# A change to a kernel

A Trainium2 kernel in Tile for eight cores. Each change is traced through the code before it is run; then its result is given, and at the end why.

## The inputs

From the reference program:

~~~python
D_MODEL = 1024
BATCH = 1
SEQ = 512
DEPTH = 1
DA_HEADS = 8
DA_DK = 64
DA_DV = 2 * DA_DK
Q_BLOCK = 128
ML_HEADS = 4
ML_DK = 128
ML_DV = 256
ML_CHUNK = 128
CONV_K = 4
PEER_HEADS = 8
PEER_TOPK = 16
N_KEYS = 128
N_EXPERTS = N_KEYS * N_KEYS
PEER_DKEY = 128
PEER_CHUNK = 128
DA_QK_W = DA_HEADS * 2 * DA_DK
DA_V_W = DA_HEADS * DA_DV
ML_QK_W = ML_HEADS * ML_DK
ML_V_W = ML_HEADS * ML_DV
IN_SIZES = (DA_QK_W, DA_QK_W, DA_V_W, ML_QK_W, ML_QK_W, ML_V_W, ML_V_W,
            ML_HEADS, ML_HEADS, D_MODEL, D_MODEL)
IN_W = sum(IN_SIZES)
ALPHA = (2 * DEPTH) ** 0.25
BETA = (8 * DEPTH) ** -0.25
LN_EPS = 1e-5
kernel_name = "hybrid_diffattn_mlstm_peer_deepnorm_adaln"
~~~

The reference program's inputs, by name, type and shape, before any split over the cores:

~~~text
x: bfloat16 [1, 512, 1024]
c: bfloat16 [1, 1024]
w_ada: bfloat16 [1, 1024, 6144]
b_ada: bfloat16 [1, 6144]
w_in: bfloat16 [1, 1024, 8200]
b_if: bfloat16 [1, 2, 4]
conv_w: bfloat16 [1, 4, 1024]
conv_b: bfloat16 [1, 1024]
da_lambda: bfloat16 [1, 4, 64]
da_subln_g: bfloat16 [1, 128]
ml_norm_g: bfloat16 [1, 1024]
w_br_attn: bfloat16 [1, 1024, 1024]
w_br_mlstm: bfloat16 [1, 1024, 1024]
w_out: bfloat16 [1, 1024, 1024]
ln1_g: bfloat16 [1, 1024]
ln1_b: bfloat16 [1, 1024]
peer_wq: bfloat16 [1, 1024, 1024]
peer_keys: bfloat16 [1, 2, 128, 64]
peer_u: bfloat16 [1, 16384, 1024]
peer_v: bfloat16 [1, 16384, 1024]
ln2_g: bfloat16 [1, 1024]
ln2_b: bfloat16 [1, 1024]
~~~

## The kernel

This version passes the check below. Parts that the changes do not touch are left out, as marked.

~~~python
import math
import numpy as np
import ml_dtypes
import concourse.bass as bass
from concourse import mybir
F32 = mybir.dt.float32
BF = mybir.dt.bfloat16
U32 = mybir.dt.uint32
A = mybir.ActivationFunctionType
O = mybir.AluOpType
X = mybir.AxisListType.X
DBG = None
WARM = 10
WARM2 = 9
U0 = 0
T = 512
D = 1024
G8 = [list(range(8))]
AX = ("core_a", "core_b", "hbm")
ALPHA = 2.0 ** 0.25
EPS = 1e-5
NEG = -1.0e30
OFF = dict(daq=0, dak=1024, dav=2048, mlq=3072, mlk=3584, mlv=4096, mlo=5120,
           mli=6144, mlf=6148, ga=6152, gm=7176)
def input_shard_spec():
    return {
        "peer_u": (None, AX, None),
        "peer_v": (None, AX, None),
    }
# ... lines 30 to 43 left out
CAND = [(0, 16), (1, 8), (2, 5), (3, 4), (4, 3), (5, 2), (6, 2), (7, 2)] + [(j, 1) for j in range(8, 16)]
def kernel(tc, ins, outs):
    nc = tc.nc
    V, S, P, PE = nc.vector, nc.scalar, nc.gpsimd, nc.tensor
    out = outs[0]
    def dump(name, ap):
        if DBG is None:
            return
        t = nc.dram_tensor("dbg_" + name, list(ap.shape), ap.dtype)
        nc.sync.dma_start(t[tuple(slice(None) for _ in ap.shape)], ap)
        DBG["dbg_" + name] = 1
# ... lines 55 to 61 left out
    ORD = mybir.DependencyInfo(mybir.DependencyClass.NoSync, mybir.DependencyReason.SCHED_ONLY)
    mm_i = [0]
    SYNC = mybir.DependencyInfo(mybir.DependencyClass.Sync, mybir.DependencyReason.DATA)
    bulk = []
    def load(dst, src, lag=4):
        d = nc.sync.dma_start(out=dst, in_=src)
        if len(bulk) >= lag:
            tc.add_manual_dep(d.ins, bulk[-lag].ins.name, SYNC, reason="bound the queue")
        bulk.append(d)
    def small(dst, src):
        nc.sync.dma_start(out=dst, in_=src)
    def evac(dst, src):
        mm_i[0] += 1
        if mm_i[0] % 2:
            S.copy(dst, src)
        else:
            V.tensor_copy(dst, src)
    cur = {}
    def open_cc(dsts):
        cur["ctx"] = tc.collective(replica_groups=G8, shared_outs=dsts, sems=len(dsts))
        cur["cc"] = cur["ctx"].__enter__()
        cur["sems"] = list(cur["cc"].sems)
    def close_cc():
        cur["ctx"].__exit__(None, None, None)
    def gather(dst, src, pat="R p f -> S p R f"):
        cc, recv = cur["cc"], cur["sems"].pop(0)
        inc = cc.remote_dma_broadcast_einops(dst, src, remote_sem=recv, repeat=pat)
        cc.wait_inc(recv, inc, acquire=[dst])
    def a2a(dst, src, pat="R P S F -> S P R F"):
        cc, recv = cur["cc"], cur["sems"].pop(0)
        inc = cc.remote_dma_broadcast_einops(dst, src, remote_sem=recv, rearrange=pat)
        cc.wait_inc(recv, inc, acquire=[dst])
    with (
        tc.sbuf_pool(name="keep", bufs=1) as kp,
# ... lines 96 to 99 left out
        tc.tile_pool(name="drm", bufs=1, space=bass.MemoryType.DRAM) as drm,
    ):
        def mm_t(bf=False):
            return psm.tile([128, 1024], BF, name="mm") if bf else psm.tile([128, 512], F32, name="mm")
        def tr_t():
            return pst.tile([128, 1024], BF, name="tr")
        def sm_t():
            return pss.tile([128, 512], F32, name="sm")
        cb = kp.tile([128, 384], BF, name="cb")
        cf = kp.tile([128, 512], F32, name="cf")
        cint = kp.tile([128, 178], U32, name="cint")
        cvec = kp.tile([128, 8], BF, name="cvec")
        onesb = kp.tile([1, 512], BF, name="onesb")
        negb = kp.tile([1, 128], BF, name="negb")
        onesf = kp.tile([128, 128], F32, name="onesf")
        mhalf = kp.tile([128, 8], F32, name="mhalf")
# ... lines 116 to 119 left out
        ones2 = kp.tile([2, 1], BF, name="ones2")
# ... lines 121 to 123 left out
        eps2 = kp.tile([1, 2], F32, name="eps2")
        V.memset(eps2[:, 0:1], 0.0)
        V.memset(eps2[:, 1:2], EPS)
        ident, maskN, maskT = (cb[:, i * 128:(i + 1) * 128] for i in range(3))
        identf, triu, pairf, quadf = (cf[:, i * 128:(i + 1) * 128] for i in range(4))
        iota7 = cint[:, 0:128]
        code50 = cint[:, 128:178]
        xres = kp.tile([128, 512], BF, name="xres")
        lnr = kp.tile([128, 2, 512], BF, name="lnr")
        lnq = kp.tile([128, 2, 256], BF, name="lnq")
        kn = kp.tile([128, 2, 64], BF, name="kn")
        uT = kp.tile([128, 4, 8, 512], BF, name="uT")
        def u_load(g, lag=2):
            d = nc.sync.dma_start_transpose(out=uT[:, g], in_=ins["peer_u"][0, g * 512:(g + 1) * 512, :])
            tc.add_manual_dep(d.ins, bulk[-lag].ins.name, SYNC, reason="bound the queue")
            bulk.append(d)
        def warm(n):
            wps = mm_t()
            for _ in range(n):
                PE.matmul(wps[:, 0:384], lhsT=ident, rhs=cb[:, 0:384], start=True, stop=True)
        def rsqrt(dst, src):
            P.tensor_tensor(dst, src, mhalf[0:src.shape[0], 0:src.shape[1]], op=O.pow)
        with tc.sbuf_pool(name="ph1", bufs=1) as p1, tc.sbuf_pool(name="ph1b", bufs=2) as p1b:
            wada_src = ins["w_ada"][0].rearrange("(p k) n -> p k n", p=128)
            xs = p1.tile([128, 4, D], BF, name="xs")
            def load_x(tb):
                nc.sync.dma_start(out=xs[:, tb], in_=ins["x"][0, tb * 128:(tb + 1) * 128, :])
            load_x(0)
            load_x(1)
            wada1 = p1.tile([128, 8, 256], BF, name="wada1")
            nc.sync.dma_start(out=wada1[:], in_=wada_src[:, :, bass.ds(pid * 256, 256)])
            bada = p1.tile([6, 128], BF, name="bada")
# ... lines 156 to 160 left out
            wn_ = p1.tile([128, 2, D], BF, name="wn")
            wnb = p1.tile([128, 8, 2], BF, name="wnb")
            wn = wn_[:].rearrange("p a d -> p (a d)").rearrange("p (k c) -> p k c", k=8)
            wt = {}
            def load_w(nm, idx):
                wt[nm] = p1.tile([128, 8, 128], BF, name="w_" + nm)
                load(wt[nm][:], win[:, :, bass.ds(idx * 128 + OFF[nm], 128)], 3)
# ... lines 168 to 173 left out
            cwr = p1.tile([4, 256], BF, name="cwr")
            small(cwr[:, 0:128], ins["conv_w"][0, :, bass.ds(head * 128, 128)])
            small(cwr[:, 128:256], ins["conv_w"][0, :, bass.ds(head * 128 + 512, 128)])
            cbr = p1.tile([1, 256], BF, name="cbr")
            small(cbr[:, 0:128], ins["conv_b"][:, bass.ds(head * 128, 128)])
            small(cbr[:, 128:256], ins["conv_b"][:, bass.ds(head * 128 + 512, 128)])
            bif = p1.tile([128, 2], BF, name="bif")
# ... lines 181 to 186 left out
            lamt = p1.tile([128, 256], BF, name="lamt")
            small(lamt[:], ins["da_lambda"][0].rearrange("a b -> (a b)").partition_broadcast(128))
            grow = p1.tile([2, 128], BF, name="grow")
# ... lines 190 to 192 left out
            cf32 = p1.tile([128, 8], F32, name="cf32")
            th = p1.tile([128, 8], F32, name="cth")
# ... lines 195 to 198 left out
            shl = p1.tile([128, 8, 2], BF, name="shl")
            V.tensor_copy(shl[:, :, 0], th[:])
            V.tensor_sub(shl[:, :, 1], th[:], shl[:, :, 0])
            mods = {nm: kp.tile([128, 8, nj], F32, name=nm) for nm, nj in [("mod1", 2), ("mod2", 4)]}
            yaall = kp.tile([128, 8, 64], BF, name="yaall")
            ymall = kp.tile([128, 8, 128], BF, name="ymall")
            gall = kp.tile([128, 8, 2, 64], BF, name="gall")
            gall_f = gall[:].rearrange("p r a t -> p r (a t)")
            open_cc([mods["mod1"][:]])
            def ada(w, nj, j0, nm):
# ... lines 209 to 214 left out
                modc = p1.tile([128, nj], F32, name=nm + "c")
# ... lines 216 to 224 left out
            sc1p = kp.tile([128, 8], F32, name="sc1p")
            V.tensor_scalar_add(sc1p[:], mod1[:, 8:16], 1.0)
            xh = xs
            acc3 = p1.tile([128, 2], F32, name="acc3")
            sq3 = p1b.tile([128, D], BF, name="p0")
            ag4 = p1.tile([128, 4, 2], F32, name="ag4")
            rs4 = p1.tile([128, 4], F32, name="rs4")
            for tb in range(3):
                st = p1b.tile([128, 2, 6], F32, name="st")
# ... lines 234 to 248 left out
            hT = p1.tile([128, 8, T], BF, name="hT")
# ... lines 250 to 266 left out
            wada2 = p1.tile([128, 8, 512], BF, name="xs")
            for hh in range(2):
                load(wada2[:, hh * 4:(hh + 1) * 4], wada_src[:, hh * 4:(hh + 1) * 4, bass.ds(pid * 512 + 2048, 512)])
            wg = p1.tile([128, 8, 256], BF, name="wg")
# ... lines 271 to 286 left out
            def load_d(nm, every=0):
                wD[nm] = w16p.tile([128, 8, D], BF, name="w16")
                src = ins[nm][0].rearrange("(k p) n -> p k n", p=128)
                for hh in range(8):
                    load(wD[nm][:, hh:hh + 1], src[:, hh:hh + 1])
                    if every and smalls:
                        small(*smalls.pop(0))
            load_d("w_br_attn")
            load_d("w_br_mlstm")
            load_d("w_out", 1)
            def zT(nm):
                ps = mm_t()
                for k in range(8):
                    PE.matmul(ps[:], lhsT=wt[nm][:, k, :], rhs=hT[:, k, :], start=(k == 0), stop=(k == 7))
                return ps
            z_sched = tc.manual_schedule(engines={mybir.EngineType.PE, mybir.EngineType.Pool})
            z_sched.__enter__()
            gif = p1.tile([128, 4, 2], F32, name="gif")
            gps = sm_t()
            mlq_ps = mm_t()
            for k in range(8):
                for tb in range(4):
# ... lines 309 to 311 left out
            biff = p1.tile([128, 2], F32, name="biff")
            V.tensor_copy(biff[:], bif[:])
            V.tensor_tensor(gif[:], gif[:], biff[:].unsqueeze(1).to_broadcast([128, 4, 2]), op=O.add)
            gi, gf = gif[:, :, 0], gif[:, :, 1]
            ab = p1.tile([128, 4], F32, name="ab")
# ... lines 317 to 319 left out
            lf = p1.tile([128, 4], F32, name="lf")
            V.scalar_tensor_tensor(lf[:], gf, 0.0, ab[:], op0=O.min, op1=O.subtract)
            ex = p1.tile([128, 4], F32, name="ex")
# ... lines 323 to 325 left out
            for nm in ["mlq", "mlk"]:
                ps = mlq_ps if nm == "mlq" else zT(nm)
                pre = pre_[nm] = p1.tile([128, 515], BF, name="pre_" + nm)
                V.memset(pre[:, 0:3], 0.0)
                S.copy(pre[:, 3:515], ps[:])
            cw_ps = mm_t()
            for i in range(2):
                PE.matmul(cw_ps[:, i * 5:i * 5 + 4], lhsT=cwr[:, i * 128:(i + 1) * 128], rhs=ident[0:4, 0:4], start=True, stop=True)
                PE.matmul(cw_ps[:, i * 5 + 4:i * 5 + 5], lhsT=cbr[:, i * 128:(i + 1) * 128], rhs=ident[0:1, 0:1], start=True, stop=True)
            cwc = p1.tile([128, 10], F32, name="cwc")
            V.tensor_copy(cwc[:], cw_ps[:, 0:10])
            def conv(nm, ci):
                pre = pre_[nm]
                cv = p1.tile([128, 512], F32, name="cv") if ci else p1b.tile([128, 512], F32, name="p0")
                c = lambda j: cwc[:, ci * 5 + j:ci * 5 + j + 1]
                if ci == 0:
                    V.tensor_scalar(cv[:], pre[:, 0:512], c(0), c(4), op0=O.mult, op1=O.add)
                    for j in range(1, 4):
                        V.scalar_tensor_tensor(cv[:], pre[:, j:j + 512], c(j), cv[:], op0=O.mult, op1=O.add)
                else:
                    P.tensor_scalar(cv[:], pre[:, 0:512], c(0), c(4), op0=O.mult, op1=O.add)
                    for j in range(1, 4):
                        cj = p1.tile([128, 512], F32, name="cj")
                        P.tensor_scalar_mul(cj[:], pre[:, j:j + 512], c(j))
                        P.tensor_tensor(cv[:], cv[:], cj[:], op=O.add)
                return cv
            def silu(nm, cv):
                tq = p1b.tile([128, 512], F32, name="p1")
                S.activation(tq[:], cv[:], A.Tanh, scale=0.5)
                qkT[nm] = p1.tile([128, 512], BF, name="T_" + nm)
                V.scalar_tensor_tensor(qkT[nm][:], tq[:], 1.0, cv[:], op0=O.add, op1=O.mult)
            cvk = conv("mlk", 1)
            cvq = conv("mlq", 0)
            qT = p1.tile([128, 512], BF, name="qT")
            kT = p1.tile([128, 512], BF, name="kT")
            ps = zT("daq")
            S.mul(qT[:], ps[:], 0.125)
            ps = zT("dak")
            S.copy(kT[:], ps[:])
            cum = sm_t()
            PE.matmul(cum[:, 0:4], lhsT=triu, rhs=lf[:], start=True, stop=False)
            PE.matmul(cum[:, 0:4], lhsT=onesf[:], rhs=ex[:], start=False, stop=True)
            cc_ = p1.tile([128, 4], F32, name="cc_")
            V.tensor_sub(cc_[:], gi, cum[:, 0:4])
            bsb = p1.tile([128, 4], F32, name="bsb")
            V.tensor_sub(bsb[:], gi, cc_[:])
            yaT = p1.tile([128, 8, 64], BF, name="yaT")
            ymT = p1.tile([128, 8, 128], BF, name="ymT")
            P.memset(ymT[:, :, 64:128], 0.0)
            ssq = p1.tile([128, 8], F32, name="ssq")
            s0s = p1.tile([128, 4], F32, name="s0s")
            def scores(qb):
                n = 128 * (qb + 1)
                pr, sm1 = [], None
                for m in range(2):
                    sc = mm_t()
                    PE.matmul(sc[:, 0:n], lhsT=qT[m * 64:(m + 1) * 64, qb * 128:(qb + 1) * 128], rhs=kT[m * 64:(m + 1) * 64, 0:n], start=True, stop=False)
                    PE.matmul(sc[:, n - 128:n], lhsT=ident, rhs=maskN, start=False, stop=True)
                    mx = p1b.tile([128, 1], F32, name=f"mx{m}")
                    V.tensor_reduce(mx[:], sc[:, 0:n], axis=X, op=O.max, negate=True)
                    p = p1b.tile([128, 512], F32, name=f"p{m}")
                    if m == 0:
                        acc = s0s[:, qb:qb + 1]
                    else:
                        sm1 = p1b.tile([128, 1], F32, name="sm1")
                        acc = sm1[:]
                    S.activation(p[:, 0:n], sc[:, 0:n], A.Exp, bias=mx[:], accum_out=acc)
                    pr.append(p)
                return pr, sm1
            a_ins = {}
            def attend_a(qb, pr, sm1):
                n = 128 * (qb + 1)
                V.reciprocal(sm1[:], sm1[:])
                V.tensor_scalar(sm1[:], sm1[:], s0s[:, qb:qb + 1], nlam[:], op0=O.mult, op1=O.mult)
                a = p1b.tile([128, 512], BF, name="a")
                a_ins[qb] = V.scalar_tensor_tensor(a[:, 0:n], pr[1][:, 0:n], sm1[:], pr[0][:, 0:n], op0=O.mult, op1=O.add)
                return a
            def attend_t(qb, a):
                n = 128 * (qb + 1)
                tp = tr_t()
                for kb in range(qb + 1):
                    PE.transpose(tp[:, kb * 128:(kb + 1) * 128], a[:, kb * 128:(kb + 1) * 128], ident)
                aT = p1.tile([128, n], BF, name=f"aT{qb}")
                S.copy(aT[:, 0:n], tp[:, 0:n])
                return aT
            def attend_v(qb, aT):
                for kb in range(qb + 1):
                    PE.matmul(oda[:, qb * 128:(qb + 1) * 128], lhsT=aT[:, kb * 128:(kb + 1) * 128], rhs=vda[:, kb, :], start=(kb == 0), stop=(kb == qb))
            def attend_sq(qb):
                junk = p1b.tile([128, 128], BF, name="junk")
                S.activation(junk[:, 0:128], oda[:, qb * 128:(qb + 1) * 128], A.Square, accum_out=ssq[:, qb:qb + 1])
            vml = p1.tile([128, 4, 129], BF, name="vml")
            vda = p1.tile([128, 4, 128], BF, name="vda")
            V.memset(vml[:, :, 128:129], 1.0)
            def values(tb):
                ps = mm_t()
                for k in range(8):
                    PE.matmul(ps[:, 0:256], lhsT=hT[:, k, tb * 128:(tb + 1) * 128], rhs=wn[:, k, :], start=(k == 0), stop=(k == 7))
                S.copy(vml[:, tb, 0:128], ps[:, 0:128])
                S.copy(vda[:, tb, :], ps[:, 128:256])
            chl = p1.tile([128, 2, 4], BF, name="chl")
            V.tensor_copy(chl[:, 0], cc_[:])
            V.tensor_sub(chl[:, 1], cc_[:], chl[:, 0])
            crow = sm_t()
            for tb in range(4):
                for hl in range(2):
                    PE.matmul(crow[0:1, tb * 128:(tb + 1) * 128], lhsT=chl[:, hl, tb:tb + 1], rhs=ident, start=(hl == 0), stop=(hl == 1))
            lp = p1.tile([128, 2], F32, name="lp")
            ljunk = p1.tile([128, 2, 64], F32, name="ljunk")
# ... lines 435 to 437 left out
            nlam = p1.tile([128, 1], F32, name="nlam")
            lpe = p1.tile([128, 2], F32, name="lpe")
# ... lines 440 to 442 left out
            crs = p1b.tile([128, 512], F32, name="p0")[0:1]
            S.copy(crs[:], crow[0:1, :])
            Mr = p1.tile([1, 512], F32, name="Mr")
            V.tensor_tensor_scan(Mr[:], crs[:], crs[:], 0.0, op0=O.max, op1=O.max)
            Mhl = p1.tile([1, 2, 512], BF, name="Mhl")
# ... lines 448 to 456 left out
            to = p1.tile([128, 512], BF, name="to")
            sgo = p1.tile([128, 512], BF, name="sgo")
# ... lines 459 to 463 left out
            for tb in range(4):
                for hl in range(2):
                    PE.matmul(emp[:, tb:tb + 1], lhsT=Mhl[:, hl, tb * 128:(tb + 1) * 128], rhs=onesb[0:1, 0:1], start=(hl == 0), stop=(hl == 1))
            emt = p1.tile([128, 4], F32, name="emt")
            V.tensor_add(emt[:], bsb[:], emp[:, 0:4])
            S.activation(emt[:], emt[:], A.Exp, scale=-1.0)
            bps = mm_t()
            for hl in range(2):
                PE.matmul(bps[:], lhsT=negb[:], rhs=Mhl[:, hl, :], start=(hl == 0), stop=(hl == 1))
            PT = p1.tile([128, 4, 512], BF, name="PT")
            Es = []
            for j in range(4):
                n = 512 - 128 * j
                E = p1.tile([128, n], F32, name=f"E{j}")
                S.activation(E[:], bps[:, j * 128:512], A.Exp, bias=cc_[:, j:j + 1])
                P.affine_select(out=E[:, 0:128], in_=E[:, 0:128], pattern=[[1, 128]], compare_op=O.is_ge, fill=0.0, base=0, channel_multiplier=-1)
                Es.append(E)
            def pt_block(j):
                n = 512 - 128 * j
                sp = mm_t()
                PE.matmul(sp[:, 0:n], lhsT=qkT["mlk"][:, j * 128:(j + 1) * 128], rhs=qkT["mlq"][:, j * 128:512], start=True, stop=True)
                pti = V.scalar_tensor_tensor(PT[:, j, j * 128:512], sp[:, 0:n], 0.25 * 128 ** -0.5, Es[j][:], op0=O.mult, op1=O.mult)
                if j == 1:
                    tc.add_manual_dep(pti.ins, a_ins[3].ins.name, ORD, reason="vector order")
            values(2)
            gates = p1.tile([128, 8, 2, 64], BF, name="gates")
            def gate_z(i):
                ps = mm_t()
                for k in range(8):
                    PE.matmul(ps[:], lhsT=wg[:, k, i * 128:(i + 1) * 128], rhs=hT[:, k, :], start=(k == 0), stop=(k == 7))
                S.activation(gates[:, :, i, :], ps[:].rearrange("p (s t) -> p s t", s=8), A.Tanh, scale=0.5)
# ... lines 495 to 501 left out
            gml = p1.tile([128, 2], F32, name="gml")
            gmp = emp
            PE.matmul(gmp[:, 8:10], lhsT=grow[:], rhs=ident[0:2, 0:2], start=True, stop=True)
            V.tensor_scalar_mul(gml[:, 0:1], gmp[:, 8:9], 0.5)
            V.tensor_scalar_mul(gml[:, 1:2], gmp[:, 9:10], 0.8)
# ... lines 507 to 513 left out
            nq = p1.tile([128, 4], F32, name="nq")
            def num(tb):
                nu = mm_t()
                for j in range(tb + 1):
                    PE.matmul(nu[:, 0:129], lhsT=PT[:, j, tb * 128:(tb + 1) * 128], rhs=vml[:, j, :], start=(j == 0), stop=(j == tb))
                nums.append(nu)
                junk = p1b.tile([128, 128], BF, name="junk")
                S.activation(junk[:, 0:128], nu[:, 0:128], A.Square, accum_out=ssq[:, 4 + tb:5 + tb])
                V.tensor_copy(nq[:, tb:tb + 1], nu[:, 128:129])
                yb = p1.tile([128, 128], BF, name=f"yb{tb}")
                V.tensor_copy(yb[:], nu[:, 0:128])
                ybs.append(yb)
            def den():
                V.scalar_tensor_tensor(nq[:], nq[:], -1.0, nq[:], op0=O.mult, op1=O.max)
                V.tensor_max(nq[:], nq[:], emt[:])
                V.scalar_tensor_tensor(nq[:], nq[:], 0.5 * EPS, nq[:], op0=O.mult, op1=O.mult)
                V.scalar_tensor_tensor(nq[:], ssq[:, 4:8], 1.0 / 256, nq[:], op0=O.mult, op1=O.add)
                V.tensor_copy(dhl[:, 0], nq[:])
                V.tensor_sub(dhl[:, 1], nq[:], dhl[:, 0])
            dhl = p1.tile([128, 2, 4], BF, name="dhl")
# ... lines 534 to 540 left out
                attend_v(qb, aT[qb])
            for qb in range(4):
                attend_sq(qb)
            sa = p1.tile([128, 4], F32, name="sa")
            V.scalar_tensor_tensor(s0s[:], s0s[:], EPS, s0s[:], op0=O.mult, op1=O.mult)
            V.scalar_tensor_tensor(sa[:], ssq[:, 0:4], 1.0 / 128, s0s[:], op0=O.mult, op1=O.add)
            rsqrt(sa[:], sa[:])
            for tb in range(4):
                PE.transpose(tpm[:, tb * 128:(tb + 1) * 128], ybs[tb][:], ident)
            V.tensor_mul(ymT[:, :, 0:64], tpm[:, 0:512].rearrange("p (s t) -> p s t", s=8), sgo[:].rearrange("p (s t) -> p s t", s=8))
            dn = mm_t()
            for tb in range(4):
                PE.matmul(dn[0:2, tb * 128:(tb + 1) * 128], lhsT=dhl[:, :, tb], rhs=ident, start=True, stop=True)
            S.copy(ymT[0:2, :, 64:128], dn[0:2, :].rearrange("p (s t) -> p s t", s=8))
            a2a(ymall[:], ymT[:])
            m2hl = p1.tile([128, 2, 32], BF, name="m2hl")
            V.tensor_copy(m2hl[:, 0], mod2)
            V.tensor_sub(m2hl[:, 1], mod2, m2hl[:, 0])
            rows = kp.tile([128, 3, 512], F32, name="rows")
            gt2q = kp.tile([128, 256], F32, name="gt2q")
            def mod_row(q):
                rp = mm_t()
                for dh in range(2):
                    for j in range(4):
                        for hl in range(2):
                            c = q * 8 + dh * 4 + j
                            PE.matmul(rp[dh * 64:(dh + 1) * 64, j * 128:(j + 1) * 128], lhsT=m2hl[:, hl, c:c + 1].to_broadcast([128, 64]), rhs=ident,
                                      start=(hl == 0), stop=(hl == 1))
                S.activation(rows[:, q, :], rp[:], A.Identity, scale=(0.5 if q == 0 else 1.0), bias=(1.0 if q == 2 else 0.0))
            tp = tr_t()
            for qb in range(4):
                yb = p1.tile([128, 128], BF, name=f"ya{qb}")
                V.tensor_scalar_mul(yb[:], oda[:, qb * 128:(qb + 1) * 128], sa[:, qb:qb + 1])
                PE.transpose(tp[:, qb * 128:(qb + 1) * 128], yb[:], ident)
            V.tensor_scalar_mul(yaT[:].rearrange("p s t -> p (s t)"), tp[:, 0:512], gml[:, 1:2])
            a2a(yaall[:], yaT[:])
            mod_row(0)
            close_cc()
            ymv = ymall[:].rearrange("p (a b) c -> p a b c", b=2)
            rp = sm_t()
            for r in range(8):
                PE.matmul(rp[0:64, r // 2:r // 2 + 1], lhsT=ymall[0:2, r, 64:128], rhs=ones2[:], start=(r % 2 == 0), stop=(r % 2 == 1))
            rn = kp.tile([64, 4], F32, name="rn")
            V.tensor_copy(rn[:], rp[0:64, 0:4])
            rsqrt(rn[:], rn[:])
            rhl = kp.tile([64, 2, 4], BF, name="rhl")
            V.tensor_copy(rhl[:, 0], rn[:])
            V.tensor_sub(rhl[:, 1], rn[:], rhl[:, 0])
            load_d("peer_wq", 1)
            u_load(3, 4)
            mod_row(1)
            mod_row(2)
            rp = mm_t()
            for dq in range(4):
                for j in range(2):
                    for hl in range(2):
                        c = 24 + dq * 2 + j
                        PE.matmul(rp[dq * 32:(dq + 1) * 32, j * 128:(j + 1) * 128], lhsT=m2hl[:, hl, c:c + 1].to_broadcast([128, 32]), rhs=ident,
                                  start=(hl == 0), stop=(hl == 1), tile_position=(0, dq * 32))
            S.copy(gt2q[:], rp[:, 0:256])
            rb = mm_t()
            for h in range(4):
                for hl in range(2):
                    PE.matmul(rb[:, h * 64:(h + 1) * 64], lhsT=rhl[:, hl, h:h + 1].to_broadcast([64, 128]), rhs=ident[0:64, 0:64], start=(hl == 0), stop=(hl == 1))
            ymn = kp.tile([128, 8, 64], BF, name="ymn")
            V.tensor_tensor(ymn[:].rearrange("p (a b) t -> p a b t", b=2), ymv[:, :, :, 0:64],
                            rb[:, 0:256].rearrange("p (a t) -> p a t", a=4).unsqueeze(2).to_broadcast([128, 4, 2, 64]), op=O.mult)
        with tc.sbuf_pool(name="ph2b", bufs=4, reuse_waits="tile") as p2b, tc.sbuf_pool(name="ph2", bufs=1, reuse_waits="tile") as p2:
            def proj(w, act):
                ps = mm_t()
                for j in range(8):
                    for r in range(8):
                        PE.matmul(ps[:, j * 64:(j + 1) * 64], lhsT=w[:, r, j * 128:(j + 1) * 128], rhs=act[:, r, :], start=(r == 0), stop=(r == 7))
                return ps
            gate4 = gall[:].rearrange("p (a g) b t -> p a g b t", g=2)
            pa = proj(wD["w_br_attn"], yaall)
            ya_ = p2.tile([128, 8, 64], F32, name="ya_")
            V.scalar_tensor_tensor(ya_[:].rearrange("p (a b) t -> p a b t", b=2), gate4[:, :, 0], 1.0, pa[:].rearrange("p (a b t) -> p a b t", a=4, b=2), op0=O.add, op1=O.mult)
            ym_ = p2.tile([128, 8, 64], F32, name="ym_")
            yT = p2.tile([128, 8, 64], BF, name="yT")
            for jh in range(2):
                js = slice(jh * 4, jh * 4 + 4)
                pm = mm_t()
                for j in range(4):
                    for r in range(8):
                        PE.matmul(pm[:, j * 64:(j + 1) * 64], lhsT=wD["w_br_mlstm"][:, r, (jh * 4 + j) * 128:(jh * 4 + j + 1) * 128], rhs=ymn[:, r, :], start=(r == 0), stop=(r == 7))
                ymi = V.scalar_tensor_tensor(ym_[:, js].rearrange("p (a b) t -> p a b t", b=2), gate4[:, jh * 2:jh * 2 + 2, 1], 1.0, pm[:, 0:256].rearrange("p (a b t) -> p a b t", a=2, b=2), op0=O.add, op1=O.mult)
                if jh:
                    tc.add_manual_dep(ymi.ins, yti.ins.name, SYNC, reason="order")
                yti = V.tensor_add(yT[:, js], ya_[:, js], ym_[:, js])
            po = mm_t()
            for kh in range(2):
                for dh in range(2):
                    for k in range(kh * 4, kh * 4 + 4):
                        PE.matmul(po[dh * 64:(dh + 1) * 64, :], lhsT=yT[:, k, :], rhs=wD["w_out"][:, k, dh * 512:(dh + 1) * 512], start=(k == 0), stop=(k == 7))
            scr = p2.tile([128, 512], F32, name="scr")
            def lnorm(dst, src, nm, g, b, fill=0, avg=pairf, st=None):
                if st is None:
                    st = p2.tile([128, 6], F32, name=nm + "st")
                    V.bn_stats(st[:], src)
                ag = p2.tile([128, 2], F32, name=nm + "ag")
                V.bn_aggr(ag[:], st[:])
                V.scalar_tensor_tensor(ag[:, 1:2], ag[:, 0:1], ag[:, 0:1], ag[:, 1:2], op0=O.mult, op1=O.add)
                pp = sm_t()
                warm(fill)
                PE.matmul(pp[:, 0:2], lhsT=onesf[0:1, :], rhs=eps2[:], start=True, stop=False)
                PE.matmul(pp[:, 0:2], lhsT=avg, rhs=ag[:], start=False, stop=True)
                mu = p2.tile([128, 2], F32, name=nm + "mu")
                V.tensor_copy(mu[:], pp[:, 0:2])
                var = p2.tile([128, 1], F32, name=nm + "var")
                V.scalar_tensor_tensor(var[:], mu[:, 0:1], mu[:, 0:1], mu[:, 1:2], op0=O.mult, op1=O.subtract, reverse1=True)
                rsqrt(var[:], var[:])
                sc = scr[:, 0:src.shape[1]]
                V.scalar_tensor_tensor(sc, src, mu[:, 0:1], g, op0=O.subtract, op1=O.mult)
                V.scalar_tensor_tensor(dst, sc, var[:], b, op0=O.mult, op1=O.add)
            keysT = p2.tile([128, 128], BF, name="keysT")
            tp = tr_t()
            PE.transpose(tp[:, 0:128], kn[:].rearrange("n a d -> n (a d)"), ident)
            V.tensor_copy(keysT[:], tp[:, 0:128])
            u1 = p2.tile([128, 512], F32, name="u1")
            V.tensor_mul(u1[:], po[:], rows[:, 0, :])
            V.scalar_tensor_tensor(u1[:], xres[:], ALPHA, u1[:], op0=O.mult, op1=O.add)
            x1 = p2.tile([128, 512], F32, name="x1")
            lnorm(x1[:], u1[:], "l1", lnr[:, 0, :], lnr[:, 1, :], 10)
            x1q = p2.tile([128, 2, 256], F32, name="x1q")
            for h in range(2):
                for dq in range(4):
                    small(x1q[dq * 32:(dq + 1) * 32, h, :], x1[(dq // 2) * 64 + h * 32:(dq // 2) * 64 + h * 32 + 32, (dq % 2) * 256:(dq % 2 + 1) * 256])
            h2 = p2.tile([128, 512], BF, name="h2")
            lnorm(h2[:], x1[:], "l2", rows[:, 2, :], rows[:, 1, :], 12)
            warm(WARM2)
            tp = tr_t()
            for j in range(4):
                PE.transpose(tp[:, j * 128:(j + 1) * 128], h2[:, j * 128:(j + 1) * 128], ident)
            h2T = p2.tile([128, 4, 2, 64], BF, name="h2T")
            h2t = p2.tile([128, 2, 8, 256], BF, name="h2all")
            h2all = [h2t[:, i] for i in range(2)]
            gsend = [w16p.tile([128, 8, 16, 64], BF, name="w16")[:].rearrange("p s e t -> p (s e t)").rearrange("p (h s e t) -> p h s e t", h=2, s=8, e=16)][0]
            grecv = [w16p.tile([128, 8, 16, 64], BF, name="w16")[:].rearrange("p s e t -> p (s e t)").rearrange("p (h s e t) -> p h s e t", h=2, s=8, e=16)][0]
            open_cc([h2all[0], h2all[1]] + [grecv[:, h].rearrange("p r e t -> p r (e t)") for h in range(2)])
            for i in range(2):
                (V.tensor_copy, S.copy)[i](h2T[:, 2 * i:2 * i + 2].rearrange("p j d t -> p (j d t)"), tp[:, i * 256:(i + 1) * 256])
                gather(h2all[i], h2T[:, 2 * i:2 * i + 2].rearrange("p j d t -> p (j d t)"))
            h2v = [h2all[i].rearrange("p r (j d t) -> p r j d t", j=2, d=2) for i in range(2)]
            dump("x1", x1[:])
            dump("h2", h2[:])
            pq = mm_t()
            for h in range(8):
                for kk in range(8):
                    dh, j = kk // 4, kk % 4
                    PE.matmul(pq[:, h * 64:(h + 1) * 64], lhsT=wD["peer_wq"][:, kk, h * 128:(h + 1) * 128], rhs=h2T[:, j, dh, :], start=(kk == 0), stop=(kk == 7))
            irep = p2.tile([128, 128, 16], BF, name="irep")
            P.iota(irep[:], pattern=[[1, 128], [0, 16]], base=0, channel_multiplier=0, allow_small_or_imprecise_dtypes=True)
            j16 = p2b.tile([128, 16, 128], BF, name="t4k")
            P.iota(j16[:], pattern=[[1, 16], [0, 128]], base=0, channel_multiplier=0, allow_small_or_imprecise_dtypes=True)
            qpT = p2.tile([128, 8, 64], BF, name="qpT")
            S.copy(qpT[:].rearrange("p h t -> p (h t)"), pq[:])
            actT = w16p.tile([128, 16, 512], BF, name="w16")
            act_first, act_ps = [], {}
            def act_block(e, k0=0, k1=8):
                if k0 == 0:
                    act_ps[e] = mm_t()
                ps = act_ps[e]
                for kk in range(k0, k1):
                    j, dh = kk // 2, kk % 2
                    mm_ins = PE.matmul(ps[:], lhsT=uT[:, e // 4, dh * 4 + j, (e % 4) * 128:(e % 4 + 1) * 128], rhs=h2v[j // 2][:, :, j % 2, dh, :], start=(kk == 0), stop=(kk == 7))
                    if not act_first:
                        act_first.append(mm_ins.ins.name)
                if k1 == 8:
                    S.activation(actT[:, e, :], ps[:], A.Gelu)
            act_block(0, 0, 4)
            ss = p2.tile([128, 2, 4, 128], U32, name="ss")
            sv = p2.tile([128, 2, 4, 16], F32, name="sv")
            for p in range(2):
                sp = mm_t()
                for g in range(4):
                    PE.matmul(sp[:, g * 128:(g + 1) * 128], lhsT=qpT[p * 64:(p + 1) * 64, 2 * g:2 * g + 2, :].rearrange("p h t -> p (h t)"), rhs=keysT[p * 64:(p + 1) * 64, :], start=True, stop=True)
                V.scalar_tensor_tensor(ss[:, p], sp[:].bitcast(U32).rearrange("p (g n) -> p g n", g=4), 0xFFFFFF80, iota7.unsqueeze(1).to_broadcast([128, 4, 128]),
                                       op0=O.bitwise_and, op1=O.bitwise_or)
            act_block(0, 4, 8)
# ... lines 721 to 729 left out
            siu = p2.tile([128, 2, 4, 16], U32, name="siu")
            V.tensor_scalar(siu[:], sv[:].bitcast(U32), 127, None, op0=O.bitwise_and)
            sirep = p2b.tile([128, 16, 8, 16], BF, name="t4k")
            S.copy(sirep[:], siu[:].rearrange("p a g j -> p j (a g)").unsqueeze(3).to_broadcast([128, 16, 8, 16]))
            cand = p2.tile([128, 4, 50], F32, name="cand")
            c0 = 0
            for j1, n in [(0, 16), (1, 8), (2, 5), (3, 4), (4, 3)]:
                V.tensor_tensor(cand[:, :, c0:c0 + n], sv[:, 1, :, 0:n], sv[:, 0, :, j1:j1 + 1].to_broadcast([128, 4, n]), op=O.add)
                c0 += n
            V.tensor_tensor(cand[:, :, 36:42].rearrange("p g (a b) -> p g a b", a=3), sv[:, 1, :, 0:2].unsqueeze(2).to_broadcast([128, 4, 3, 2]),
                            sv[:, 0, :, 5:8].unsqueeze(3).to_broadcast([128, 4, 3, 2]), op=O.add)
            V.tensor_tensor(cand[:, :, 42:50], sv[:, 0, :, 8:16], sv[:, 1, :, 0:1].to_broadcast([128, 4, 8]), op=O.add)
            candu = cand[:].bitcast(U32)
            V.scalar_tensor_tensor(candu, candu, 0xFFFFFF00, code50.unsqueeze(1).to_broadcast([128, 4, 50]), op0=O.bitwise_and, op1=O.bitwise_or)
            cv = p2.tile([128, 4, 16], F32, name="cv")
            for g in range(4):
# ... lines 746 to 749 left out
            ef = p2.tile([128, 4, 16], F32, name="ef")
            V.tensor_tensor(ef[:], cv[:], cv[:, :, 0:1].to_broadcast([128, 4, 16]), op=O.subtract)
            S.activation(ef[:], ef[:], A.Exp)
            jj = p2.tile([128, 2, 4, 16], U32, name="jj")
            V.tensor_scalar(jj[:, 0], cv[:].bitcast(U32), 255, 4, op0=O.bitwise_and, op1=O.logical_shift_right)
            V.tensor_scalar(jj[:, 1], cv[:].bitcast(U32), 15, None, op0=O.bitwise_and)
            jf = p2.tile([128, 128], BF, name="jf")
            V.tensor_copy(jf[:], jj[:].rearrange("p i g k -> p (i g k)"))
            eq = p2b.tile([128, 16, 128], BF, name="t4k")
            V.tensor_tensor(eq[:], j16[:], jf[:].unsqueeze(1).to_broadcast([128, 16, 128]), op=O.is_equal)
            V.tensor_tensor(eq[:], eq[:], sirep[:].rearrange("p j a k -> p j (a k)"), op=O.mult)
            for n in (8, 4, 2):
                V.tensor_tensor(eq[:, 0:n], eq[:, 0:n], eq[:, n:2 * n], op=O.add)
            vals = p2.tile([128, 192], BF, name="vals")
            V.tensor_tensor(vals[:, 0:128], eq[:, 0], eq[:, 1], op=O.add)
            es = p2.tile([128, 4], F32, name="es")
            V.reduce_sum(es[:], ef[:], axis=X)
            V.reciprocal(es[:], es[:])
            V.tensor_tensor(vals[:, 128:192].rearrange("p (g k) -> p g k", g=4), ef[:], es[:].unsqueeze(2).to_broadcast([128, 4, 16]), op=O.mult)
            dump("vals", vals[:])
            vsel = p2.tile([128, 3, 64], BF, name="vsel")
            def sel():
                for hh in range(2):
                    vps = sm_t()
                    for q in range(3):
                        PE.matmul(vps[hh * 64:(hh + 1) * 64, q * 64:(q + 1) * 64],
                                  lhsT=vals[hh * 64:(hh + 1) * 64, q * 64:(q + 1) * 64],
                                  rhs=ident[hh * 64:(hh + 1) * 64, hh * 64:(hh + 1) * 64], start=True, stop=True)
                    V.tensor_copy(vsel[hh * 64:(hh + 1) * 64].rearrange("p q t -> p (q t)"), vps[hh * 64:(hh + 1) * 64, 0:192])
            def g_chunk(q):
                oa = p2b.tile([128, 128, 16], BF, name="t4k")
                ob = p2b.tile([128, 128, 16], BF, name="t4k")
                tsl = slice(q * 16, (q + 1) * 16)
                V.tensor_tensor(ob[:], irep[:], vsel[:, 1, tsl].unsqueeze(1).to_broadcast([128, 128, 16]), op=O.is_equal)
                V.tensor_tensor(ob[:], ob[:], vsel[:, 2, tsl].unsqueeze(1).to_broadcast([128, 128, 16]), op=O.mult)
                V.tensor_tensor(oa[:], irep[:], vsel[:, 0, tsl].unsqueeze(1).to_broadcast([128, 128, 16]), op=O.is_equal)
                for t4 in range(4):
                    gp = mm_t()
                    for tt in range(4):
                        t = t4 * 4 + tt
                        PE.matmul(gp[:, tt * 128:(tt + 1) * 128], lhsT=ob[:, :, t], rhs=oa[:, :, t], start=True, stop=True)
                    h, tq0 = q // 2, (q % 2) * 16 + t4 * 4
                    dst = gsend[:, h].rearrange("p s e t -> p (s e) t")[:, :, tq0:tq0 + 4]
                    S.copy(dst, gp[:].rearrange("p (t i) -> p i t", t=4))
                if q % 2 == 1:
                    h = q // 2
                    a2a(grecv[:, h].rearrange("p r e t -> p r (e t)"), gsend[:, h].rearrange("p s e t -> p s (e t)"))
            if True:
# ... lines 798 to 804 left out
                for e in range(12, 16):
                    act_block(e)
            z_sched.__exit__(None, None, None)
            close_cc()
            vt = p2.tile([128, 16, D], BF, name="vt")
            vsrc = ins["peer_v"][0].rearrange("(e p) d -> p e d", p=128)
            for q in range(16):
                d = nc.sync.dma_start(out=vt[:, q:q + 1], in_=vsrc[:, q:q + 1])
                tc.add_manual_dep(d.ins, (act_first[0] if q < 4 else bulk[-4].ins.name), SYNC, reason="after the exchange")
                bulk.append(d)
            wTt = w16p.tile([128, 2, 16, 256], BF, name="w16")
# ... lines 816 to 821 left out
            yfb = w16p.tile([128, 2, 2, 2048], BF, name="w16")
# ... lines 823 to 831 left out
            oall = p2.tile([128, 2, 8, 256], BF, name="h2all")
            f3 = lambda ap: ap.rearrange("p r a t -> p r (a t)")
            open_cc([f3(yfr[0][0]), f3(yfr[0][1]), f3(yfr[1][0]), oall[:, 0], f3(yfr[1][1]), f3(yfr[1][2]), oall[:, 1]])
            def chunk(ps, h, dc, es):
                for e in es:
                    PE.matmul(ps[:, 0:256], lhsT=vt[:, e, dc * 128:(dc + 1) * 128], rhs=wTt[:, h, e, :], start=(e == 0), stop=(e == 15))
            def put(ps, h, i, a):
                evac(yfT[h][i][:, :, a, :], ps[:, 0:256].rearrange("p (s t) -> p s t", s=8))
            def send(h, i):
                a2a(f3(yfr[h][i]), f3(yfT[h][i]))
            def piece(h, i, mid=None):
                for a, dc in enumerate(pieces[h][i]):
                    if a == 1 and mid:
                        mid()
                    ps = mm_t()
                    chunk(ps, h, dc, range(16))
                    put(ps, h, i, a)
                send(h, i)
            o1 = p2.tile([128, 2, 256], F32, name="o1")
            ost = p2.tile([128, 2, 2, 6], F32, name="ost")
            ob_ = p2.tile([128, 2, 256], BF, name="ob_")
            def reduce_piece(h, i, yp):
                for a, dc in enumerate(pieces[h][i]):
                    dq, j = dc // 2, dc % 2
                    for r in range(8):
                        red = PE.matmul(yp[dq * 32:(dq + 1) * 32, 0:128], lhsT=yfr[h][i][:, r, a, :], rhs=ident, start=(r == 0), stop=(r == 7), tile_position=(0, dq * 32))
                return red
            def residual(h, j, yp):
                cs = slice(j * 128, (j + 1) * 128)
                V.tensor_mul(o1[:, h, cs], yp[:, 0:128], gt2q[:, cs])
                V.scalar_tensor_tensor(o1[:, h, cs], x1q[:, h, cs], ALPHA, o1[:, h, cs], op0=O.mult, op1=O.add)
                V.bn_stats(ost[:, h, j, :], o1[:, h, cs])
            late = []
            def finish(h):
                lnorm(ob_[:, h], o1[:, h], f"l3{h}", lnq[:, 0, :], lnq[:, 1, :], avg=quadf, st=ost[:, h].rearrange("p a b -> p (a b)"))
                gather(oall[:, h], ob_[:, h])
                for dq in range(4):
                    eng = nc.sync if dq % 2 == 0 else nc.scalar
                    d = eng.dma_start(out=out[0].rearrange("(r h t) d -> h t r d", r=8, h=2)[h][:, :, dq * 256:(dq + 1) * 256], in_=oall[dq * 32:(dq + 1) * 32, h])
                    if h == 0:
                        late.append(d)
            f_sched = tc.manual_schedule(engines={mybir.EngineType.PE})
            f_sched.__enter__()
            ps4 = [mm_t() for _ in range(4)]
            for a in range(4):
                chunk(ps4[a], 0, pieces[0][0][a], range(12))
# ... lines 878 to 888 left out
            residual(0, 1, yp)
            piece(1, 1, lambda: finish(0))
            yp = sm_t()
            reduce_piece(1, 0, yp)
# ... lines 893 to 897 left out
            for d in late:
                tc.add_manual_dep(d.ins, red.ins.name, SYNC, reason="after the last exchange")
            residual(1, 1, yp)
            finish(1)
            close_cc()
            f_sched.__exit__(None, None, None)
~~~

## The check

Each version is built for the chip and then run in the instruction-level simulator with its race detector on. The run must end, and the outputs must be finite and agree with the reference within bounds. A version can fail by a data race, a semaphore race, a deadlock, NaN or inf, wrong values, a read of memory that it has not written, or a refusal by the build. The simulator fills memory that was never written with NaN and refuses most reads of bytes that still belong to an earlier tile. Tile gives a tile its slot at its first write; tiles of one tag take their slots in the order in which the code first writes them, while other ready work may be reordered; a deadlock over slots is found when the kernel is built.

## Change 1, to the kernel above

~~~diff
--- before.py
+++ after.py
@@ -553,7 +553,7 @@
                 PE.matmul(dn[0:2, tb * 128:(tb + 1) * 128], lhsT=dhl[:, :, tb], rhs=ident, start=True, stop=True)
             S.copy(ymT[0:2, :, 64:128], dn[0:2, :].rearrange("p (s t) -> p s t", s=8))
             a2a(ymall[:], ymT[:])
-            m2hl = p1.tile([128, 2, 32], BF, name="m2hl")
+            m2hl = kp.tile([128, 2, 32], BF, name="m2hl")
             V.tensor_copy(m2hl[:, 0], mod2)
             V.tensor_sub(m2hl[:, 1], mod2, m2hl[:, 0])
             rows = kp.tile([128, 3, 512], F32, name="rows")
@@ -589,31 +589,20 @@
             load_d("peer_wq", 1)
             u_load(3, 4)
             mod_row(1)
-            mod_row(2)
-            rp = mm_t()
-            for dq in range(4):
-                for j in range(2):
-                    for hl in range(2):
-                        c = 24 + dq * 2 + j
-                        PE.matmul(rp[dq * 32:(dq + 1) * 32, j * 128:(j + 1) * 128], lhsT=m2hl[:, hl, c:c + 1].to_broadcast([128, 32]), rhs=ident,
-                                  start=(hl == 0), stop=(hl == 1), tile_position=(0, dq * 32))
-            S.copy(gt2q[:], rp[:, 0:256])
-            rb = mm_t()
-            for h in range(4):
-                for hl in range(2):
-                    PE.matmul(rb[:, h * 64:(h + 1) * 64], lhsT=rhl[:, hl, h:h + 1].to_broadcast([64, 128]), rhs=ident[0:64, 0:64], start=(hl == 0), stop=(hl == 1))
-            ymn = kp.tile([128, 8, 64], BF, name="ymn")
-            V.tensor_tensor(ymn[:].rearrange("p (a b) t -> p a b t", b=2), ymv[:, :, :, 0:64],
-                            rb[:, 0:256].rearrange("p (a t) -> p a t", a=4).unsqueeze(2).to_broadcast([128, 4, 2, 64]), op=O.mult)
         with tc.sbuf_pool(name="ph2b", bufs=4, reuse_waits="tile") as p2b, tc.sbuf_pool(name="ph2", bufs=1, reuse_waits="tile") as p2:
-            def proj(w, act):
-                ps = mm_t()
-                for j in range(8):
-                    for r in range(8):
-                        PE.matmul(ps[:, j * 64:(j + 1) * 64], lhsT=w[:, r, j * 128:(j + 1) * 128], rhs=act[:, r, :], start=(r == 0), stop=(r == 7))
-                return ps
             gate4 = gall[:].rearrange("p (a g) b t -> p a g b t", g=2)
-            pa = proj(wD["w_br_attn"], yaall)
+            pa = mm_t()
+            for j in range(8):
+                for r in range(8):
+                    PE.matmul(pa[:, j * 64:(j + 1) * 64], lhsT=wD["w_br_attn"][:, r, j * 128:(j + 1) * 128], rhs=yaall[:, r, :], start=(r == 0), stop=(r == 7))
+                if j == 3:
+                    rb = mm_t()
+                    for h in range(4):
+                        for hl in range(2):
+                            PE.matmul(rb[:, h * 64:(h + 1) * 64], lhsT=rhl[:, hl, h:h + 1].to_broadcast([64, 128]), rhs=ident[0:64, 0:64], start=(hl == 0), stop=(hl == 1))
+                    ymn = kp.tile([128, 8, 64], BF, name="ymn")
+                    V.tensor_tensor(ymn[:].rearrange("p (a b) t -> p a b t", b=2), ymv[:, :, :, 0:64],
+                                    rb[:, 0:256].rearrange("p (a t) -> p a t", a=4).unsqueeze(2).to_broadcast([128, 4, 2, 64]), op=O.mult)
             ya_ = p2.tile([128, 8, 64], F32, name="ya_")
             V.scalar_tensor_tensor(ya_[:].rearrange("p (a b) t -> p a b t", b=2), gate4[:, :, 0], 1.0, pa[:].rearrange("p (a b t) -> p a b t", a=4, b=2), op0=O.add, op1=O.mult)
             ym_ = p2.tile([128, 8, 64], F32, name="ym_")
@@ -634,7 +623,7 @@
                     for k in range(kh * 4, kh * 4 + 4):
                         PE.matmul(po[dh * 64:(dh + 1) * 64, :], lhsT=yT[:, k, :], rhs=wD["w_out"][:, k, dh * 512:(dh + 1) * 512], start=(k == 0), stop=(k == 7))
             scr = p2.tile([128, 512], F32, name="scr")
-            def lnorm(dst, src, nm, g, b, fill=0, avg=pairf, st=None):
+            def lnorm(dst, src, nm, g, b, fill=lambda: None, avg=pairf, st=None):
                 if st is None:
                     st = p2.tile([128, 6], F32, name=nm + "st")
                     V.bn_stats(st[:], src)
@@ -642,7 +631,7 @@
                 V.bn_aggr(ag[:], st[:])
                 V.scalar_tensor_tensor(ag[:, 1:2], ag[:, 0:1], ag[:, 0:1], ag[:, 1:2], op0=O.mult, op1=O.add)
                 pp = sm_t()
-                warm(fill)
+                fill()
                 PE.matmul(pp[:, 0:2], lhsT=onesf[0:1, :], rhs=eps2[:], start=True, stop=False)
                 PE.matmul(pp[:, 0:2], lhsT=avg, rhs=ag[:], start=False, stop=True)
                 mu = p2.tile([128, 2], F32, name=nm + "mu")
@@ -657,17 +646,26 @@
             tp = tr_t()
             PE.transpose(tp[:, 0:128], kn[:].rearrange("n a d -> n (a d)"), ident)
             V.tensor_copy(keysT[:], tp[:, 0:128])
+            def mod_gt2():
+                rp = mm_t()
+                for dq in range(4):
+                    for j in range(2):
+                        for hl in range(2):
+                            c = 24 + dq * 2 + j
+                            PE.matmul(rp[dq * 32:(dq + 1) * 32, j * 128:(j + 1) * 128], lhsT=m2hl[:, hl, c:c + 1].to_broadcast([128, 32]), rhs=ident,
+                                      start=(hl == 0), stop=(hl == 1), tile_position=(0, dq * 32))
+                S.copy(gt2q[:], rp[:, 0:256])
             u1 = p2.tile([128, 512], F32, name="u1")
             V.tensor_mul(u1[:], po[:], rows[:, 0, :])
             V.scalar_tensor_tensor(u1[:], xres[:], ALPHA, u1[:], op0=O.mult, op1=O.add)
             x1 = p2.tile([128, 512], F32, name="x1")
-            lnorm(x1[:], u1[:], "l1", lnr[:, 0, :], lnr[:, 1, :], 10)
+            lnorm(x1[:], u1[:], "l1", lnr[:, 0, :], lnr[:, 1, :], lambda: (mod_row(2), mod_gt2()))
             x1q = p2.tile([128, 2, 256], F32, name="x1q")
             for h in range(2):
                 for dq in range(4):
                     small(x1q[dq * 32:(dq + 1) * 32, h, :], x1[(dq // 2) * 64 + h * 32:(dq // 2) * 64 + h * 32 + 32, (dq % 2) * 256:(dq % 2 + 1) * 256])
             h2 = p2.tile([128, 512], BF, name="h2")
-            lnorm(h2[:], x1[:], "l2", rows[:, 2, :], rows[:, 1, :], 12)
+            lnorm(h2[:], x1[:], "l2", rows[:, 2, :], rows[:, 1, :], lambda: warm(12))
             warm(WARM2)
             tp = tr_t()
             for j in range(4):
~~~

### Trace

1. The diff, hunk by hunk.
   - Hunk 1: `m2hl`, [128, 2, 32] BF, moves from pool `p1` to `kp`.
   - Hunk 2, removals: `mod_row(2)`, the `gt2q` block, the `rb` block and `ymn` leave the `p1` scope, and `proj` goes.
   - Hunk 2, additions: the `pa` loop is written out, with `rb` (tag `mm`) and `ymn` (`kp`) placed after j = 3.
   - Hunks 3 and 4: the `fill` argument of `lnorm` becomes a callable, called where `warm(fill)` stood.
   - Hunk 5: `mod_gt2` is defined; the `l1` call passes `lambda: (mod_row(2), mod_gt2())`; the `l2` call passes `lambda: warm(12)`.

2. `m2hl`. Size is 2*32*2 = 128 bytes per partition. It is written by `V.tensor_copy(m2hl[:, 0], mod2)` and `V.tensor_sub(m2hl[:, 1], mod2, m2hl[:, 0])`, under the same name and before `mod_row(0)`. Does a later read meet reused bytes? Its last reads are now in the `l1` fill, after the `p1` block has closed and while `p2` tiles take that space. In `p1` that would have been a stale read. In `kp`, whose `with` encloses both phases, the bytes live to the end. The move is what makes the late reads legal.

3. Other operands of the late `mod_row(2)` and `mod_gt2`.
   - `mod_row` is a Python function defined in the `p1` block but still bound after it. It uses `mm_t`, `m2hl`, `ident` (a slice of `cb`, in `kp`) and `rows` (in `kp`).
   - `mod_gt2` uses `m2hl`, `ident`, `gt2q`; `gt2q = kp.tile([128, 256], F32, name="gt2q")` still runs in the earlier block.
   - No `p1` tile remains among them. Indices for `mod_row(2)` are c = 16 + dh*4 + j, from 16 to 23; for `mod_gt2`, c = 24 to 31. Both lie within 32.

4. Operands of the moved `rb`/`ymn`. `rhl` is `kp` [64, 2, 4], written by two V instructions before the `p1` block ends. `ymv` is a view of `ymall`, also `kp`. `ymn` is allocated in `kp` at j == 3, while `p2` and `p2b` are open. Is a `kp` allocation inside an inner pool acceptable? The printed code allocates `rows`, `rn` and `rhl` in `kp` while `p1` and `p1b` are open, so a late `kp` tile is an ordinary use of that pool. `ymn` is the same 1024 bytes as before, already counted in both phases; the only growth in the second phase is 128 bytes. The total cannot be formed, as the bufs of `w16p` are left out.

5. The `pa` bank, by hand.
   - `pa` is [128, 512] F32 = 2048 bytes, one bank.
   - At j = 0, r = 0 has `start=True`, r = 7 has `stop=True`, columns 0:64. At j = 3, columns 192:256 finish. Then `rb` is written into its own `mm` tile, hence another bank.
   - `rb` has h = 0..3, each a start/stop pair of hl, columns 0:256. Then j = 4 starts columns 256:320 of `pa`.
   - Could the start flags of `rb` clear the bits of `pa`? The Trainium skill's PSUM page bounds the clearing to the bank that holds the output, so another bank is untouched. Besides, no group of `pa` is open there: j = 3 stopped and j = 4 begins with its own start. At j = 7, columns 448:512, the last group stops.
   - The arithmetic equals that of the removed `proj`.

6. Bank conflict around step 5. `ymn` on V reads `rb` while PE writes `pa` columns from 256 on. Those are two live `mm` tiles, so two banks. The read of `pa` by the `ya_` instruction follows all 64 matmuls as a tracked dependency. No same-bank overlap arises.

7. Slots of tag `mm` and a possible deadlock. PE is under `z_sched`, so its order is the printed one. How many `mm` tiles must live at once? `ps4 = [mm_t() for _ in range(4)]` needs at least four, and all four are partly filled before any evacuation.
   - Around the change: `pa` and `rb` live together (2). `rb` frees after `ymn`, whose other input `ymall` is acquired by the `wait_inc` in its `a2a`; `pa` frees after `ya_`, whose inputs are `gall` and `pa`.
   - Next `pm` for jh = 0, `pm` for jh = 1, then `po`. Each reader needs only earlier PE work, so the ring turns.
   - In the `l1` fill: `po` may still be held until `V.tensor_mul(u1[:], po[:], rows[:, 0, :])`, which depends on `po` and on `mod_row(0)`, both earlier. Then two tiles `rp` are evacuated by `S.activation` and `S.copy`, depending on nothing later.
   - No reader waits for a PE instruction behind the writer of a new slot, so no cycle forms.

8. Inside `lnorm`. `pp = sm_t()` is called, then `fill()`, then the first write of `pp`. The fill touches only tag `mm`, so tag `sm` keeps its order. The `eps2` matmul opens the `pp` group after the fill and closes it with the `avg` matmul; no foreign matmul falls between them. In `finish`, `fill` is the default `lambda: None`; formerly `warm(0)` named a tile that was never written, so nothing is lost. The call `lambda: warm(12)` issues matmuls as before, and `WARM2` is untouched.

9. Readers of `rows` and `gt2q`. `rows[:, 2, :]` is written by `S.activation(rows[:, q, :], ...)` in the `l1` fill; its first reader is the `l2` call's `V.scalar_tensor_tensor(sc, src, mu[:, 0:1], g, ...)`, traced afterwards, so a RAW edge exists. `rows[:, 1, :]` is still filled by `mod_row(1)` earlier. `l1` itself takes `lnr`, not `rows`. `gt2q` is first read in `residual`, much later than `mod_gt2`. `ymn` is first read by the `pm` loop, after j = 7. No read precedes its write in trace order.

10. Legality of moved instructions. `mod_gt2` keeps `tile_position=(0, dq * 32)` with output partitions dq*32, all within one row tile starting at 0. The two-term groups sit in separate 32-partition quadrants or complete in turn, so no start flag clears an open group. `ymn` reads one PSUM input (`rb`) and one SBUF input (`ymv`); the skill's PSUM page allows a single PSUM tensor input on VectorE. `rb` contracts 64 partitions on both operands.

11. Neighbours and waits. Every removed block contained only traced compute instructions; no `wait_inc`, collective or manual dependency went with it. `mod_row(2)` still follows `close_cc()` of the first exchange and precedes the second `open_cc`. The dependency `ymi` on `yti` is untouched. In `z_sched`, Pool carries `rsqrt` after `rn`, which precedes `rb` as before; in `l1`, the Pool `rsqrt(var)` follows `pp`, and the fill waits on no Pool work. Pool and PE therefore cannot block each other.

12. Weighing. The riskiest new access is the read of `m2hl` after `p1` is gone, closed by `m2hl = kp.tile([128, 2, 32], BF, name="m2hl")`. Next is `rows[:, 2, :]`, closed by the `l1` fill preceding the `l2` call. The remaining doubt is the late `kp` allocation of `ymn` and the 128 bytes against an unseen total. The forecast is a pass.

Verdict before the run: it passes the check (chance of passing: 85 in 100).

### Result

The version passed the check.

## Why change 1 passed

A near version deadlocked:

~~~text
concourse.bass_interp.DeadlockException: Deadlock detected!
Core 0, ins I-959, BassTilePoolBoundary (release boundary of pool ph1) from kernel.py::146 deadlocked waiting for instruction I-1175, InstMatmult from kernel.py::655 to complete in instruction I-959
Core 0, ins I-959, BassTilePoolBoundary (release boundary of pool ph1) from kernel.py::146 deadlocked waiting for instruction I-1150, InstMatmult from kernel.py::567 to complete in instruction I-959
Core 0, ins I-959, BassTilePoolBoundary (release boundary of pool ph1) from kernel.py::146 deadlocked waiting for instruction I-1177, InstMatmult from kernel.py::655 to complete in instruction I-959
[cut]
~~~

From that version to this one:

~~~diff
--- before.py
+++ after.py
@@ -554,5 +554,5 @@
             S.copy(ymT[0:2, :, 64:128], dn[0:2, :].rearrange("p (s t) -> p s t", s=8))
             a2a(ymall[:], ymT[:])
-            m2hl = p1.tile([128, 2, 32], BF, name="m2hl")
+            m2hl = kp.tile([128, 2, 32], BF, name="m2hl")
             V.tensor_copy(m2hl[:, 0], mod2)
             V.tensor_sub(m2hl[:, 1], mod2, m2hl[:, 0])
~~~

The easiest place to break was `m2hl`. The removed lines ran `mod_row(2)` and the `gt2q` matmuls inside the `ph1` pool's block. They now run at `fill()` in the first `lnorm`, after that pool has closed.

`m2hl = kp.tile([128, 2, 32], BF, name="m2hl")` keeps this right: `kp` stays open through both phases, so closing `ph1` need not wait for these readers.

The near version differs only in `p1.tile` on that line. Its message shows I-959, the release boundary of pool ph1, waiting for matmuls I-1175, I-1177 and I-1150, which are likely the `mod_gt2` and `mod_row(2)` matmuls that read `m2hl`. Rule, from the message: a pool's release boundary waits for the readers of its tiles.

The cycle's other half is cut from the message. Likely, `ph2` tiles such as `ya_` and `yT` take the released space and wait for the boundary. The `po` matmuls read `yT`, and `z_sched` keeps PE in written order, so the late matmuls stand behind them.

The other late operands, `rows`, `gt2q` and `ident`, lie in `kp`. `rows[:, 2, :]` is written before the second `lnorm` reads it.

On a chip. No chip run of this version is shown, and a pass in the simulator leaves that open.

The trace in hindsight. The deciding step is 2, with 3 covering the other late operands. Step 2 is false in "In `p1` that would have been a stale read": the near version's run ended in a deadlock at I-959, the release boundary of ph1. The step named the right line but the wrong failure, and step 7's deadlock search covered only the `mm` slots and not the pool boundary. Recounted and right: 2*32*2 = 128 bytes for `m2hl`, c from 16 to 23 and from 24 to 31, and 64 matmuls into `pa`. Step 11 miscounts in "`close_cc()` of the first exchange" and "the second `open_cc`": `open_cc([mods["mod1"][:]])` gives one semaphore and the two printed `a2a` calls before that `close_cc()` each pop one, so another `open_cc` must stand in the left-out lines; the order that the step rests on is right. Step 4 left the space total open because lines are left out; the pass settles that it fits and that the late `ymn` allocation in `kp` is accepted.

To carry over. When matmuls are moved past the end of a pool's block, check that every tile they read lies in a pool that stays open; otherwise the closing pool's release boundary can wait for readers that stand behind work in the next pool.
